# Two-layer transformer trunk: top-k latent attention, windowed attention, feed-forward blocks

A Trainium2 kernel in raw Bass, and a series of changes to it. Each change is traced through the code, then its result is given.

The kernel keeps the activations of 512 tokens on chip and streams weight slabs through the two slots of `raw`. The scalar engine copies each slab to a float32r high part, Pool subtracts to get the low part, and the tensor engine adds three products per tile in `mm3`. Layer A scores keys with an indexer, keeps the top 128 in `topk_round`, and runs its heads as a pipeline over steps `k`. Layer B runs windowed attention two heads at a time in `b_step`, and each layer ends in a gated feed-forward block. The code is hand-scheduled per engine, and only counted semaphores such as `lo_done`, `unit_done`, `qa_done` and `bneg_done` order the engines on the eight banks of `ps`.

## The inputs

The reference program's inputs, by name, type and shape:

~~~text
x: float32 [1, 512, 1024]
rel_bias: float32 [32, 16]
attn_norm: float32 [2, 1024]
ffn_norm: float32 [2, 1024]
final_norm: float32 [1024]
a_w_in: float32 [1, 1024, 2760]
a_latent_norm: float32 [1, 128]
a_w_uv: float32 [1, 16, 128, 64]
a_w_out: float32 [1, 1024, 1024]
b_w_in: float32 [1, 1024, 1280]
b_b_in: float32 [1, 1280]
b_sinks: float32 [1, 16]
b_w_out: float32 [1, 1024, 1024]
b_b_out: float32 [1, 1024]
ffn_w_gate_up: float32 [2, 1024, 5632]
ffn_w_down: float32 [2, 2816, 1024]
~~~

## The kernel

This version passes the check below. Parts that the changes do not touch are left out, as marked.

~~~python
from contextlib import ExitStack
import numpy as np
import concourse.bass as bass
from concourse import mybir
F32 = mybir.dt.float32
F32R = mybir.dt.float32r
ALU = mybir.AluOpType
ACT = mybir.ActivationFunctionType
P = 128
D = 1024
T = 512
DM = D // P
NB = T // P
FF = 2816
FT = FF // P
H = 16
R = 128
DH = 64
JI = 8
TOPK = 128
BUCKETS, MAX_DIST = 32, 128
EPS = 1e-6
BIG = 1e30
TAKEN = -3e38
A_CKV, A_QI, A_KI = H * R, H * R + R, H * R + R + JI * DH
OFF = [0, P, 3 * P, 6 * P]
CAUSAL = 10 * P
OFFB = [0, P, 3 * P, 5 * P]
WIN = 7 * P
C_ID, C_DUP, C_CAUSAL, C_WIN, C_HOT = 0, P, 2 * P, 3 * P, 5 * P
GLEN = 640
C_END = C_HOT + GLEN
# ... lines 33 to 36 left out
SLOT = 2048
KD = FT // 2
CUT_WIDE, CUT_DOWN = (1024, 2048), (768, KD * P)
def units_through(n):
    for s0, u0, per in ((S_D1, U_D1, 1), (S_F1, U_F1, 2), (S_BO, U_BO, 2), (S_BQ, U_BQ, 2),
                        (S_BK, U_BK, 2), (S_D0, U_D0, 1), (0, 0, 2)):
        if n >= s0:
            return u0 + per * (n - s0 + 1)
def held(engine, value):
    if isinstance(value, int):
        return value
    value = engine.snap(value)
    engine.to_reg(value)
    return value
Q_OF_STEP = {0: 3, 1: 4, 3: 5, 4: 6, 5: 7}
def is_down(n):
    return S_D0 <= n < S_BK or n >= S_D1
# ... lines 54 to 69 left out
def trunk(nc, x_in, rel_bias, par_in, a_w_in, a_w_uv, a_w_out, b_w_in, b_sinks, b_w_out,
          w_gate_up, w_down, consts, bias_row, bias_toep, out):
    ctx = ExitStack()
    with ctx:
        def sb(name, shape, dt=F32, where=ctx):
            return where.enter_context(nc.sbuf_tensor(name, shape, dt))
        def sem(name):
            return ctx.enter_context(nc.semaphore(name))
# ... lines 78 to 140 left out
        def v_slot(buf, h0, s):
            return buf[:, 1 - h0 // 8, s * T:(s + 1) * T]
        def v_pair(buf, h, s):
            at = s * T + (h % 8 // 2) * P
            return buf[:, 1 - h // 8, at:at + P]
        def own(h):
            return slice((h % 2) * DH, (h % 2) * DH + DH)
# ... lines 148 to 181 left out
        ps = ctx.enter_context(nc.psum_tensor("ps", [P, 8, T], F32))
# ... lines 183 to 186 left out
        G_ATTN, G_FFN, G_FINAL, B_IN, B_OUT, G_LAT = (0, 8), (16, 24), 32, 40, 50, 58
        GAIN = [G_ATTN[0], G_FFN[0], G_ATTN[1], G_FFN[1]]
# ... lines 189 to 241 left out
        TAB = 16
        def pieces(buf, n):
            if S_BQ <= n < S_BO:
                if buf is raw:
                    v = buf[:, n % 2, :].rearrange("p (k a j c) -> p a k j c", k=DM, a=2, j=2)
                else:
                    v = buf[:, n % 2, :].rearrange("p (k j a c) -> p a k j c", k=DM, a=2, j=2)
                return [v[:, a, :, :, :] for a in range(2)]
            cut = CUT_DOWN if is_down(n) else CUT_WIDE
            return [buf[:, n % 2, 0:cut[0]], buf[:, n % 2, cut[0]:cut[1]]]
        block = ctx.enter_context(nc.Block())
        @block.sync
        def _(sp):
            def slab(n, it, src):
                for dst, s in src(n % 2):
                    if n >= 2:
                        sp.wait_ge(lo_done, 2 * (n - 1) + 4 * it)
                    sp.dma_start(dst, s).then_inc(raw_full[n % 2], 16)
            def wide(w, c0):
                def src(slot):
                    v = raw[:, slot, :].rearrange("p (k n) -> p k n", k=DM)
                    g = w.rearrange("(k p) n -> p k n", p=P)
                    return [(v[:, 4 * i:4 * i + 4, :], g[:, 4 * i:4 * i + 4, bass.ds(c0, 256)])
                            for i in range(2)]
                return src
            def two_halves(w, c0, c1):
                def src(slot):
                    v = raw[:, slot, :].rearrange("p (k n) -> p k n", k=DM)
                    g = w.rearrange("(k p) n -> p k n", p=P)
                    return [(v[:, :, 0:P], g[:, :, bass.ds(c0, P)]),
                            (v[:, :, P:2 * P], g[:, :, bass.ds(c1, P)])]
                return src
            def down(w, c, m):
                def src(slot):
                    v = raw[:, slot, 0:KD * P].rearrange("p (k n) -> p k n", k=KD)
                    g = w.rearrange("(k p) n -> p k n", p=P)
                    return [(v[:, a:b, :], g[:, c * KD + a:c * KD + b, bass.ds(m * P, P)])
                            for a, b in ((0, 6), (6, KD))]
                return src
            def feed_forward(layer, s_gu, s_d):
                w = w_gate_up[layer]
                with sp.Fori(0, FT // 2) as i:
                    for v in range(2):
                        slab(s_gu + v, i, two_halves(w, (2 * i + v) * P, (2 * i + v) * P + FF))
                with sp.Fori(0, DM) as m:
                    for c in range(2):
                        slab(s_d + c, m, down(w_down[layer], c, m))
# ... lines 289 to 292 left out
            aw = a_w_in[0].rearrange("(k p) n -> p k n", p=P)
            sp.dma_start(r0[:, :, 0:DH + JI], aw[:, :, A_KI:A_KI + DH + JI]).then_inc(raw_full[0], 16)
            sp.dma_start(r0[:, :, P:2 * P], aw[:, :, A_CKV:A_CKV + R]).then_inc(raw_full[0], 16)
            slab(1, 0, wide(a_w_in[0], A_QI))
# ... lines 297 to 307 left out
            def toep_in(h):
                if h >= 2:
                    sp.wait_ge(neg_done, 4 * (h - 1))
                sp.dma_start(toep[:, h % 2, :], bias_toep[h]).then_inc(toep_full[h % 2], 16)
# ... lines 312 to 326 left out
            def pair_in(j):
                par = j % 2
                for a in range(2):
                    if j >= 2:
                        sp.wait_ge(bbias_done, 2 * (j - 1))
                    sp.dma_start(b_toep[:, par, a, :], bias_toep[j + a * (H // 2), :, T - 2 * P:T])\
                        .then_inc(btoep_full[par], 16)
            def bo_slab(n):
                v = raw[:, n % 2, :].rearrange("p (k n) -> p k n", k=DM)
                c0 = (n - S_BO) * 256
                for a in range(2):
                    sp.wait_ge(lo_done, 2 * (n - 1))
                    sp.dma_start(v[a * DH:(a + 1) * DH, :, :],
                                 b_w_out[0, a * 512:(a + 1) * 512, c0:c0 + 256]
                                 .rearrange("(k p) n -> p k n", p=DH)).then_inc(raw_full[n % 2], 16)
            pair_in(0)
            pair_in(1)
# ... lines 344 to 357 left out
            sp.wait_ge(out_done, 16 * NB)
        @block.gpsimd
        def _(pool):
            def split_lo_half(n, half, it=0):
                pool.wait_ge(hi_done, 2 * n + half + 1 + 4 * it)
                nc.gpsimd.tensor_tensor(pieces(w_lo, n)[half], pieces(raw, n)[half],
                                        pieces(w_hi, n)[half].bitcast(F32), ALU.subtract)\
                    .then_inc(lo_done, 1)
            def split_lo(n, it=0):
                for half in range(2):
                    split_lo_half(n, half, it)
            nc.gpsimd.memset(ones[:, :], 1.0).then_inc(set_up, 1)
            nc.gpsimd.memset(eps[:, :], EPS).then_inc(set_up, 1)
            nc.gpsimd.memset(ss[:, :], 0.0).then_inc(set_up, 1)
            nc.gpsimd.memset(raw[:, 0, :].rearrange("p (k n) -> p k n", k=DM)[:, :, DH + JI:P], 0.0)\
                .then_inc(set_up, 1)
            nc.gpsimd.memset(work[:, :], 0.0).then_inc(set_up, 1)
            pool.wait_ge(tab_in, TAB)
            pool.wait_ge(set_up, 5)
            for i in range(1, NB):
                d = OFF[i] - P + i * P
                nc.gpsimd.tensor_tensor(work[:, d:d + P], work[:, d:d + P], causal, ALU.subtract)\
                    .then_inc(acc_zero, 1)
            for n in range(S_A2 + 2):
                split_lo(n)
            def q_part(h):
                if h == 0:
                    pool.wait_ge(row_out, 16)
                pool.wait_ge(qh_done, h + 1)
                nc.gpsimd.tensor_tensor(q_lo[:, h, :], q_new[h % 2], q_hi[:, h, :].bitcast(F32),
                                        ALU.subtract).then_inc(ql_done, 1)
            for i in range(6):
                q_part(2 * i)
                q_part(2 * i + 1)
                split_lo(S_A2 + 2 + i)
                if i == 1:
                    pool.wait_ge(uvh_done, 1)
                    nc.gpsimd.tensor_tensor(uv_lo[:, :, :], uv_raw[:, :, :], uv_hi[:, :, :].bitcast(F32),
                                            ALU.subtract).then_inc(uvl_done, 1)
            for h in range(12, H):
                q_part(h)
            def normalise(h):
                par = h % 2
                pool.wait_ge(rinv_done, h + 1)
                for i in reversed(range(NB)):
                    at = prob[par][:, OFF[i]:OFF[i] + (i + 1) * P]
                    nc.gpsimd.tensor_scalar(at, at, rinv[:, par, i:i + 1], None, ALU.mult).then_inc(nrm_done, 1)
            for k in range(1, H + 1):
                normalise(k - 1)
                if k in (13, 14):
                    split_lo_half(S_AO, k - 13)
            for n in range(S_AO + 1, S_F0 + 2):
                split_lo(n)
            def feed_forward(s_gu, s_d):
                with pool.Fori(0, (FT - 2) // 2) as i:
                    for v in range(2):
                        split_lo(s_gu + 2 + v, i)
                split_lo(s_d)
                split_lo(s_d + 1)
                with pool.Fori(0, (2 * DM - 2) // 2) as i:
                    for v in range(2):
                        split_lo(s_d + 2 + v, i)
# ... lines 420 to 422 left out
            pool.wait_ge(unit_done, U_BK)
            nc.gpsimd.memset(v_hi[:, :, :, :].bitcast(F32), 0.0).then_inc(pad_done, 1)
            nc.gpsimd.memset(v_lo[:, :, :, :].bitcast(F32), 0.0).then_inc(pad_done, 1)
            split_lo(S_BQ + 1)
            for j in range(DM):
                par = j % 2
                pool.wait_ge(bqh_done, j + 1)
                nc.gpsimd.tensor_tensor(bq_lo[:, par, :], bq_raw[:, par, :],
                                        bq_hi[:, par, :].bitcast(F32), ALU.subtract).then_inc(bql_done, 1)
                for a in range(2):
                    if j >= 2:
                        pool.wait_ge(bneg_done, 8 * (j - 1))
                    pool.wait_ge(btoep_full[par], 32 * (j // 2 + 1))
                    nc.gpsimd.tensor_tensor(b_bm[:, par, a, :], b_toep[:, par, a, :], window, ALU.add)\
                        .then_inc(bbias_done, 1)
                if j in (0, 2, 5, 7):
                    split_lo(S_BQ + 2 + j // 2)
            for n in range(S_BO + 2, S_F1 + 2):
                split_lo(n)
            feed_forward(S_F1, S_D1)
        @block.tensor
        def _(pe):
            def mm3(dst, wh, wl, xh, xl, start, stop, **kw):
                nc.tensor.matmul(dst, wh, xh, start=start, stop=False, **kw)
                nc.tensor.matmul(dst, wh, xl, start=False, stop=False, **kw)
                return nc.tensor.matmul(dst, wl, xh, start=False, stop=stop, **kw)
            def tile(dst, n, it, col, ncol, rhs_hi, rhs_lo, k0=0, nk=DM, start=True, stop=True):
                second = 0 if S_BQ <= n < S_BO else (CUT_DOWN if nk == KD else CUT_WIDE)[0] // ncol
                for k in range(nk):
                    if col == 0 and k in (0, second):
                        pe.wait_ge(lo_done, 2 * n + 1 + (k >= second) + 4 * it)
                    c = k * ncol + col
                    last = mm3(dst, w_hi[:, n % 2, c:c + P], w_lo[:, n % 2, c:c + P],
                               rhs_hi(k0 + k), rhs_lo(k0 + k), start and k == 0, stop and k == nk - 1)
                last.then_inc(unit_done, 1)
            def first_tiles(dst, n, e):
                for k in range(DM):
                    if k in (0, CUT_WIDE[0] // 256):
                        pe.wait_ge(lo_done, 2 * n + 1 + (k > 0))
                    pe.wait_ge(xlo_done, DM * e + k + 1)
                    for u in range(2):
                        c = k * 256 + u * P
                        last = mm3(dst[u], w_hi[:, n % 2, c:c + P], w_lo[:, n % 2, c:c + P],
                                   xh(k), xl(k), k == 0, k == DM - 1)
                        if k == DM - 1:
                            last.then_inc(unit_done, 1)
            def xh(k):
                return xs_hi[:, k * T:(k + 1) * T]
            def xl(k):
                return xs_lo[:, k * T:(k + 1) * T]
            def norm_sum(e):
                pe.wait_ge(ss_done, DM * (e + 1))
                nc.tensor.matmul(ps[:, 6, :], ones[:, :], ss[:, :], start=True, stop=True).then_inc(ss_sum, 1)
            pe.wait_ge(tab_in, TAB)
            pe.wait_ge(small_in, 16)
            nc.tensor.transpose(ps[:, 7, 0:59], par_rows[:, :], ident[0:59, 0:59]).then_inc(par_t, 1)
            for m in range(DM):
                if m == 0:
# ... lines 481 to 488 left out
            pe.wait_ge(rel_one, 1)
            nc.tensor.matmul(ps[0:H, 5, :], rel_sb[:, :], hot[:, 0:T], start=True, stop=True).then_inc(g_mm, 1)
            nc.tensor.matmul(ps[0:H, 4, 0:GLEN - T], rel_sb[:, :], hot[:, T:GLEN], start=True, stop=True).then_inc(g_mm, 1)
            pe.wait_ge(x_new, 6)
            first_tiles((ps[:, 0, :], ps[:, 1, :]), 0, 0)
            pe.wait_ge(set_up, 3)
            norm_sum(0)
            tile(ps[:, 2, :], 1, 0, 0, 256, xh, xl)
            tile(ps[:, 3, :], 1, 0, P, 256, xh, xl)
            pe.wait_ge(kw_done, 2)
            nc.tensor.matmul(ps[:, 4, :], dup, kw[0:DH, :], start=True, stop=True).then_inc(ki_dup, 1)
            for i in range(1, NB):
                last = nc.tensor.transpose(ps[:, 7, i * JI:(i + 1) * JI], kw[DH:DH + JI, i * P:(i + 1) * P],
                                           ident[DH:DH + JI, DH:DH + JI])
            last.then_inc(w_tr, 1)
            pe.wait_ge(craw_done, 1)
            tile(ps[:, 0, :], 2, 0, 0, 256, xh, xl)
            tile(ps[:, 1, :], 2, 0, P, 256, xh, xl)
            pe.wait_ge(ki_l, 1)
            for i in range(1, NB):
                h = i - 1
                n = S_A2 + h // 2
                pe.wait_ge(qa_done, h + 1)
                pe.wait_ge(lo_done, 2 * n + 2)
                for j in range(JI):
                    d = h * JI + j
                    if d >= 4:
                        pe.wait_ge(relu_done, d - 3)
                    if d < 4:
                        pe.wait_ge(qi_l, d + 1)
                    r = slice(DH * (j % 2), DH * (j % 2) + DH)
                    mm3(ps[:, (d + 2) % 4, 0:(i + 1) * P], qi_hi[r, j // 2, i * P:(i + 1) * P],
                        qi_lo[r, j // 2, i * P:(i + 1) * P], ki_hi[r, 0:(i + 1) * P],
                        ki_lo[r, 0:(i + 1) * P], True, True).then_inc(dots, 1)
                    c = j * 256 + (h % 2) * P
                    last = mm3(ps[:, 4 + h % 2, :], w_hi[:, n % 2, c:c + P], w_lo[:, n % 2, c:c + P],
                               xh(j), xl(j), j == 0, j == DM - 1)
                last.then_inc(unit_done, 1)
            pe.wait_ge(csq_done, 1)
            nc.tensor.matmul(ps[:, 6, :], ones[:, :], sq[:, 0, :], start=True, stop=True).then_inc(css_sum, 1)
            pe.wait_ge(relu_done, 3 * JI)
            pe.wait_ge(qa_done, 4)
            tile(ps[:, 3, :], S_A2 + 1, 0, P, 256, xh, xl)
            def q_tile(v, i):
                pe.wait_ge(qa_done, 4 * i + v + 3)
                tile(ps[:, v, :], S_A2 + 2 + v // 2, i, (v % 2) * P, 256, xh, xl)
            with pe.Fori(0, 2) as i:
                for v in range(4):
                    q_tile(v, i)
            for v in range(3):
                q_tile(v, 2)
            tile(ps[:, 3, :], S_A2 + 7, 0, P, 256, xh, xl)
            def out_first(s0, hi, lo, done, ks, per=1):
                for k in ks:
                    pe.wait_ge(done, per * (k + 1))
                    pe.wait_ge(lo_done, 2 * s0 + 2)
                    for u in range(2):
                        c = k * 256 + u * P
                        last = mm3(ps[:, u, :], w_hi[:, s0 % 2, c:c + P], w_lo[:, s0 % 2, c:c + P],
                                   hi[:, k, :], lo[:, k, :], k == 0, k == DM - 1)
                        if k == DM - 1:
                            last.then_inc(unit_done, 1)
            def out_rest(s0, e, hi, lo):
                for m in range(2, DM):
                    if m >= 4:
                        pe.wait_ge(x_new, DM * e + m - 3)
                    tile(ps[:, m % 4, :], s0 + m // 2, 0, (m % 2) * P, 256,
                         lambda k: hi[:, k, :], lambda k: lo[:, k, :])
            def values(j):
# ... lines 558 to 563 left out
                mm3(ps[:, 4 + s, :], cT_hi[:, s * P:(s + 1) * P], cT_lo[:, s * P:(s + 1) * P],
                    uv_hi[:, h0:h0 + 8, :], uv_lo[:, h0:h0 + 8, :], True, True).then_inc(av_mm, 1)
            def logits(k):
                if k == 0:
# ... lines 568 to 625 left out
                def ff_tile(j, it=0):
                    for v in range(2):
                        if j >= 2:
                            pe.wait_ge((gate_done, up_done)[v], FT * layer + j - 1 + 2 * it)
                        tile(ps[:, 2 * (j % 2) + v, :], s_gu + j, it, v * P, 256, xh, xl)
# ... lines 631 to 637 left out
                def down_tile(m, it):
                    pe.wait_ge(x_new, DM * (e + 1) + m - 1 + 2 * it)
                    for c in range(2):
                        pe.wait_ge(al_done, FT * layer + KD * (c + 1))
                        tile(ps[:, 4 + m % 2, :], s_d + 2 * m + c, 2 * it, 0, P,
                             lambda k: act_hi[:, k, :], lambda k: act_lo[:, k, :],
                             k0=c * KD, nk=KD, start=c == 0, stop=c == 1)
                def y_turn(m, it):
                    pe.wait_ge(y_done, m + 2 * it + 1)
                    pe.wait_ge(y_copied, m + 2 * it + 1)
                    for t in range(NB):
                        last = nc.tensor.transpose(ps[:, m % 2, t * P:(t + 1) * P],
                                                   y_t[:, m % 2, t * P:(t + 1) * P], ident)
                    last.then_inc(y_tr, 1)
# ... lines 652 to 683 left out
            def b_turn(h2, a, k):
                par = k % 2
                for b in range(2):
                    pe.wait_ge(bnrm_done, 4 * (2 * h2 + a) + 3 + b)
                    if k >= 3 or a == 1:
                        pe.wait_ge(bptl_done, 4 * h2 + 2 * a - 1 + b)
                    for s in (2 * b, 2 * b + 1):
                        c0 = (s % 2) * 2 * P
                        own = OFFB[s] + (P if s else 0)
                        last = nc.tensor.transpose(ps[:, 5 + b, c0:c0 + P], b_prob[:, par, a, own:own + P], ident)
                        if s < NB - 1:
                            nxt = OFFB[s + 1]
                            last = nc.tensor.transpose(ps[:, 5 + b, c0 + P:c0 + 2 * P],
                                                       b_prob[:, par, a, nxt:nxt + P], ident)
                    last.then_inc(bpt_done, 1)
            b_project(2)
            pe.wait_ge(bkl_done, 1)
            pe.wait_ge(bqr_done, 2)
            def b_step(k):
                par = k % 2
                if 2 <= k < DM + 2:
                    h2 = k - 2
                    b_turn(h2, 0, k)
                for a in range(2):
                    if k < DM:
                        if a == 0:
                            pe.wait_ge(bql_done, k + 1)
                        r = slice(a * DH, (a + 1) * DH)
                        for b in range(2):
                            if k >= 1:
                                pe.wait_ge(bneg_done, 8 * (k - 1) + 4 * a + 2 * b + 2)
                            for i in (2 * b, 2 * b + 1):
                                n = P if i == 0 else 2 * P
                                c0 = (0, P, 0, 2 * P)[i]
                                k0 = max(i - 1, 0) * P
                                last = mm3(ps[:, 2 * a + b, c0:c0 + n], bq_hi[r, par, i * P:(i + 1) * P],
                                           bq_lo[r, par, i * P:(i + 1) * P], bk_hi[r, k0:k0 + n],
                                           bk_lo[r, k0:k0 + n], True, True)
                            last.then_inc(blg_done, 1)
                if 2 <= k < DM + 2:
                    b_turn(h2, 1, k)
                if k in Q_OF_STEP:
                    b_project(Q_OF_STEP[k])
                if k == DM:
                    pe.wait_ge(bneg_done, 8 * DM)
                if k >= DM:
                    out_first(S_BO, bo_hi, bo_lo, bol_done, range(2 * (k - DM) + 2, 2 * (k - DM) + 4))
                if 2 <= k < DM + 2:
                    for a in range(2):
                        for s in range(NB):
                            if s % 2 == 0:
# ... lines 735 to 737 left out
                            if a == 0 and s == 0 and k >= 3:
                                pe.wait_ge(bol_done, h2)
                            n = 2 * P if s < NB - 1 else P
                            last = mm3(ps[:, 7, s * P:s * P + n], v_hi[:, a, s, :], v_lo[:, a, s, :],
                                       bpt_hi[:, a, s * 2 * P:s * 2 * P + n], bpt_lo[:, a, s * 2 * P:s * 2 * P + n],
                                       a == 0 and s == 0, a == 1 and s == NB - 1, skip_group_check=True)
                    last.then_inc(bo_done, 1)
            for k in range(DM + 2):
                b_step(k)
                if k == DM - 1:
                    pe.wait_ge(bneg_done, 8 * DM - 4)
                    out_first(S_BO, bo_hi, bo_lo, bol_done, range(0, 2))
            out_first(S_BO, bo_hi, bo_lo, bol_done, range(6, DM))
# ... lines 751 to 758 left out
        def _(act):
            def split_hi(n, it=0, after=0):
                for half in range(2):
                    split_half(n, half, it, after)
            def split_half(n, half, it=0, after=0):
                if half == 0:
                    act.wait_ge(raw_full[n % 2], 32 * (n // 2 + 1) + 32 * it)
                    if n >= 2:
                        act.wait_ge(unit_done, after)
                nc.scalar.copy(pieces(w_hi, n)[half], pieces(raw, n)[half]).then_inc(hi_done, 1)
            def split_after(m, it=0):
                split_hi(m + 2, it, units_through(m) + (1 if is_down(m) else 2) * 2 * it)
# ... lines 771 to 783 left out
            def xs_hi_m(m):
                return xs_hi[:, bass.ds(m * T, T)]
            def norm(e):
                act.wait_ge(ss_sum, e + 1)
                nc.scalar.activation(std[:, :], ps[:, 6, :], ACT.Sqrt, bias=eps[:, 0:1], scale=1.0 / D)\
                    .then_inc(std_done, 1)
            def load_table(func):
                nc.scalar.activation(spare[:, 0:1], eps[:, :], func)
            for t in (1, 3):
                act.dma_start(x_tok[:, t, :], x_in[0, t * P:(t + 1) * P, :]).then_inc(x_in_s, 16)
                if t == 1:
                    act.dma_start(par_rows[:, :], par_in).then_inc(small_in, 16)
            act.dma_start(hot[:, :], consts[0:BUCKETS + 1, C_HOT:C_END]).then_inc(hot_in, 16)
            act.dma_start(rel_sb[0:BUCKETS, :], rel_bias).then_inc(hot_in, 16)
            act.wait_ge(set_up, 4)
            load_table(ACT.Sqrt)
            act.wait_ge(par_done, 1)
# ... lines 801 to 811 left out
            act.wait_ge(ki_dup, 1)
            nc.scalar.copy(ki_hi, ps[:, 4, :]).then_inc(ki_h, 1)
            for u in range(2):
                act.wait_ge(unit_done, u + 3)
                nc.scalar.copy(qi_hi[:, u, :], ps[:, 2 + u, :]).then_inc(qi_h, 1)
            split_after(1)
            for u in range(2):
                act.wait_ge(unit_done, u + 5)
                nc.scalar.copy(qi_hi[:, 2 + u, :], ps[:, u, :]).then_inc(qi_h, 1)
            split_after(2)
            def q_head(h):
                act.wait_ge(qa_done, h + 3)
                nc.scalar.copy(q_hi[:, h, :], q_new[h % 2]).then_inc(qh_done, 1)
# ... lines 825 to 827 left out
            for i in range(1, NB):
                for j in range(JI):
                    d = (i - 1) * JI + j
                    act.wait_ge(dots, d + 1)
                    if d >= 4:
                        act.wait_ge(acc_done, d - 3)
                    nc.scalar.activation(relu[:, d % 4, 0:(i + 1) * P], ps[:, (d + 2) % 4, 0:(i + 1) * P],
                                         ACT.Relu).then_inc(relu_done, 1)
                if i == 2:
                    split_after(S_A2)
# ... lines 838 to 845 left out
            act.wait_ge(uv_full, 16)
            act.wait_ge(acc_done, 3 * JI)
            nc.scalar.copy(uv_hi[:, :, :], uv_raw[:, :, :]).then_inc(uvh_done, 1)
            act.wait_ge(tab_in, TAB)
# ... lines 850 to 857 left out
            def value_hi(j):
                s, h0 = j % 4, 8 * (j // 4)
                act.wait_ge(av_mm, j + 1)
                nc.scalar.copy(v_slot(w_hi, h0, s), ps[:, 4 + s, :]).then_inc(av_h, 1)
            def split_late(n, half, heads):
                act.wait_ge(raw_full[n % 2], 32 * (n // 2 + 1))
                act.wait_ge(o_done, heads)
                nc.scalar.copy(pieces(w_hi, n)[half], pieces(raw, n)[half]).then_inc(hi_done, 1)
            def turned_hi(h):
                par = h % 2
                for t, (b, c0, n) in enumerate(((2, 7 * P, 3 * P), (1, 4 * P, 3 * P), (0, 0, 4 * P))):
                    act.wait_ge(pt_done, 3 * h + t + 1)
                    if h >= 2 and t == 0:
                        act.wait_ge(o_done, h - 1)
                    nc.scalar.copy(pt_hi[:, par, c0:c0 + n], ps[:, 3 + b, 0:n]).then_inc(pth_done, 1)
            def exponents(k):
                par = k % 2
                for i in range(NB):
                    at = prob[par][:, OFF[i]:OFF[i] + (i + 1) * P]
                    act.wait_ge(neg_done, 4 * k + i + 1)
                    nc.scalar.activation(at, at, ACT.Exp, bias=low[:, par, i:i + 1], scale=-1.0,
                                         accum_out=rsum[:, par, i:i + 1]).then_inc(exp_done, 1)
            def heads_hi(h):
                act.wait_ge(o_done, h + 1)
                nc.scalar.copy(oT_hi[own(h), h // 2, :], ps[own(h), 6 + h % 2, :]).then_inc(oTh_done, 1)
            for k in range(H + 3):
                if 2 <= k < H + 2:
                    turned_hi(k - 2)
                if k >= 4:
                    heads_hi(k - 4)
                if k < H:
                    exponents(k)
                if k < 2:
                    for j in range(4 * k, 4 * k + 4):
                        value_hi(j)
                if k in (12, 13):
                    split_late(S_AO, k - 12, 8)
            heads_hi(H - 1)
            for half in range(2):
                split_late(S_AO + 1, half, H)
            def out_proj(s0, e):
                with act.Fori(0, 2) as i:
                    for v in range(2):
                        split_after(s0 + v, i)
                        for u in range(2):
                            new_x(e, 2 * v + u + 4 * i, u, GAIN[e])
            def feed_forward(layer, e, s_gu, s_d):
                norm(e)
                load_table(ACT.Silu)
                def ff_tile(j, it=0):
# ... lines 908 to 921 left out
                def down_tile(m, it=0):
                    for c in range(2):
                        if s_d + 2 * m + c + 2 < S_END:
                            split_after(s_d + 2 * m + c, 2 * it)
                    if e + 1 < 4:
                        new_x(e + 1, m + 2 * it, m % 2, GAIN[e + 1])
                    else:
                        last_x(m, it)
# ... lines 930 to 952 left out
            def y_copy(m, par):
                n0 = held(act, m + 1)
                act.wait_ge(tab_in, TAB)
                act.wait_ge(y_tr, n0)
                nc.scalar.copy(y_tok[:, :, bass.ds(m * P, P)],
                               ps[:, par, :].rearrange("p (t c) -> p t c", t=NB)).then_inc(y_copied, 1)
# ... lines 959 to 968 left out
            act.wait_ge(kvb_done, 1)
            nc.scalar.copy(bk_hi[:, :], kv[:, 0, :]).then_inc(bkh_done, 1)
            act.wait_ge(nqb_done, 1)
            def b_bias(u):
                act.wait_ge(bqr_done, u + 1)
                nc.scalar.activation(bq_raw[:, u % 2, :], bq_raw[:, u % 2, :], ACT.Identity,
                                     bias=nq_bias[:, u:u + 1]).then_inc(bqa_done, 1)
            def b_q(j):
                if j >= 2:
                    act.wait_ge(blg_done, 4 * (j - 1))
                act.wait_ge(bqa_done, j + 1)
                nc.scalar.copy(bq_hi[:, j % 2, :], bq_raw[:, j % 2, :]).then_inc(bqh_done, 1)
            b_bias(0)
            b_q(0)
# ... lines 983 to 992 left out
            def b_step(k):
# ... lines 994 to 1009 left out
                for a in range(2):
                    if k < DM:
                        for i in range(NB):
                            n = P if i == 0 else 2 * P
                            at = b_prob[:, par, a, OFFB[i]:OFFB[i] + n]
                            act.wait_ge(bneg_done, 8 * k + 4 * a + i + 1)
                            nc.scalar.activation(at, at, ACT.Exp, bias=b_low[:, par, a, i:i + 1], scale=-1.0,
                                                 accum_out=b_rsum[:, par, a, i:i + 1])
# ... lines 1018 to 1037 left out
        def _(dve):
            def lo_part(dst, src, hi, done):
                nc.vector.tensor_tensor(dst, src, hi, ALU.subtract).then_inc(done, 1)
            def new_x(e, m, par, gain=None):
                c = DM * e + m
# ... lines 1043 to 1052 left out
            def norm(e):
                dve.wait_ge(std_done, e + 1)
                nc.vector.reciprocal(rstd[:, :], std[:, :]).then_inc(rstd_done, 1)
                nc.vector.memset(ss[:, :], 0.0).then_inc(ss_zero, 1)
                dve.wait_ge(rstd_done, e + 1)
                dve.wait_ge(ss_zero, e + 1)
            nc.vector.memset(rel_sb[BUCKETS:BUCKETS + 1, :], 1.0).then_inc(rel_one, 1)
            nc.vector.memset(rsum[:, :, :], 0.0).then_inc(qa_done, 2)
            nc.vector.memset(top8[:, :, :], 0.0).then_inc(topk, 1)
# ... lines 1062 to 1076 left out
            nc.vector.tensor_copy(g_sb[:, T:GLEN], ps[0:H, 4, 0:GLEN - T]).then_inc(g_done, 1)
            dve.wait_ge(set_up, 3)
            for m in range(DM):
                dve.wait_ge(sq_done, m + 1)
# ... lines 1081 to 1084 left out
            dve.wait_ge(unit_done, 1)
            nc.vector.tensor_tensor(kw[0:DH, :], ps[0:DH, 0, :], rstd[0:DH, :], ALU.mult).then_inc(kw_done, 1)
            nc.vector.tensor_copy(kw[DH:DH + JI, :], ps[DH:DH + JI, 0, :]).then_inc(kw_done, 1)
            dve.wait_ge(unit_done, 2)
            nc.vector.tensor_tensor(c_raw, ps[:, 1, :], rstd[:, :], ALU.mult).then_inc(craw_done, 1)
# ... lines 1090 to 1097 left out
            def q_scale(h, bank, par):
                dve.wait_ge(unit_done, U_A2 + 1 + h)
                if not (isinstance(h, int) and h < 2):
                    dve.wait_ge(ql_done, h - 1)
                nc.vector.scalar_tensor_tensor(q_new[par], ps[:, bank, :], -float(R) ** -0.5, rstd[:, :],
                                               ALU.mult, ALU.mult).then_inc(qa_done, 1)
            def topk_round(r):
                for i in range(1, NB):
                    n0 = held(dve, 6 * r + 1)
                    dve.wait_ge(acc_done, 3 * JI)
                    dve.wait_ge(topk, n0)
                    nc.vector.max(top8[:, i - 1, :], work[:, OFF[i] - P:OFF[i] - P + (i + 1) * P])\
                        .then_inc(topk, 1)
                for i in range(1, NB):
                    row = work[:, OFF[i] - P:OFF[i] - P + (i + 1) * P]
                    n0 = held(dve, 6 * r + 1 + i)
                    dve.wait_ge(acc_done, 3 * JI)
                    dve.wait_ge(topk, n0)
                    nc.vector.match_replace(out=row, in_to_replace=top8[:, i - 1, :], in_values=row,
# ... lines 1117 to 1119 left out
            for i in range(1, NB):
                n = (i + 1) * P
                row = work[:, OFF[i] - P:OFF[i] - P + n]
                for j in range(JI):
                    d = (i - 1) * JI + j
                    dve.wait_ge(relu_done, d + 1)
                    if j:
                        dve.wait_ge(acc_done, d)
# ... lines 1128 to 1157 left out
            def lowest(k):
                par = k % 2
                if k == 0:
                    dve.wait_ge(ql_done, H - 1)
                dve.wait_ge(toep_full[par], 16 * (k // 2 + 1))
                for i in range(NB):
                    n = (i + 1) * P
                    b, c0 = ((0, 0), (0, P), (1, 0), (2, 0))[i]
                    dve.wait_ge(lg_done, 3 * k + b + 1)
                    nc.vector.tensor_tensor_reduce(
                        out=prob[par][:, OFF[i]:OFF[i] + n], in0=ps[:, b, c0:c0 + n],
                        in1=toep[:, par, T - n:T], scale=1.0, scalar=3e38, op0=ALU.add, op1=ALU.min,
                        accum_out=low[:, par, i:i + 1]).then_inc(neg_done, 1)
            def value_lo(j):
                s, h0 = j % 4, 8 * (j // 4)
                dve.wait_ge(av_h, j + 1)
                lo_part(v_slot(w_lo, h0, s), ps[:, 4 + s, :], v_slot(w_hi, h0, s).bitcast(F32), av_l)
            def turned_lo(h):
                par = h % 2
                for t, (b, c0, n) in enumerate(((2, 7 * P, 3 * P), (1, 4 * P, 3 * P), (0, 0, 4 * P))):
                    dve.wait_ge(pth_done, 3 * h + t + 1)
                    lo_part(pt_lo[:, par, c0:c0 + n], ps[:, 3 + b, 0:n],
                            pt_hi[:, par, c0:c0 + n].bitcast(F32), ptl_done)
            def heads_lo(h):
                dve.wait_ge(oTh_done, h + 1)
                lo_part(oT_lo[own(h), h // 2, :], ps[own(h), 6 + h % 2, :],
                        oT_hi[own(h), h // 2, :].bitcast(F32), oTl_done)
            def invert(h):
                dve.wait_ge(exp_done, 4 * h + 4)
                nc.vector.reciprocal(rinv[:, h % 2, :], rsum[:, h % 2, :]).then_inc(rinv_done, 1)
            for k in range(H + 3):
                if 1 <= k <= H:
                    invert(k - 1)
                if k >= 4:
                    heads_lo(k - 4)
                if 2 <= k < H + 2:
                    turned_lo(k - 2)
                if k < H:
                    lowest(k)
                if k < 2:
                    for j in range(4 * k, 4 * k + 4):
                        value_lo(j)
            heads_lo(H - 1)
            def out_proj(u0, e, bias):
                with dve.Fori(0, 2) as i:
                    for v in range(4):
                        m = v + 4 * i
                        dve.wait_ge(unit_done, u0 + 1 + m)
                        if bias is None:
                            nc.vector.tensor_tensor(x[:, m, :], ps[:, v, :], x[:, m, :], ALU.add)\
                                .then_inc(x_new, 1)
                        else:
                            nc.vector.scalar_tensor_tensor(x[:, m, :], ps[:, v, :],
                                                           params[:, bass.ds(bias + m, 1)], x[:, m, :],
                                                           ALU.add, ALU.add).then_inc(x_new, 1)
                        new_x(e, m, v % 2, GAIN[e])
# ... lines 1214 to 1256 left out
            def b_scale(u):
                dve.wait_ge(unit_done, U_BQ + 1 + u)
                if u < 2:
                    dve.wait_ge(kvb_done, u + 1)
                else:
                    dve.wait_ge(bql_done, u - 1)
                nc.vector.scalar_tensor_tensor(bq_raw[:, u % 2, :], ps[:, 2 + u if u < 2 else 4, :],
                                               -float(DH) ** -0.5, rstd[:, :], ALU.mult, ALU.mult)\
                    .then_inc(bqr_done, 1)
# ... lines 1266 to 1273 left out
            def b_step(k):
# ... lines 1275 to 1285 left out
                def lo_heads(a):
                    for b, n in enumerate((4 * P, 3 * P)):
                        c0 = b * 4 * P
                        dve.wait_ge(bpth_done, 4 * (k - 2) + 2 * a + b + 1)
                        lo_part(bpt_lo[:, a, c0:c0 + n], ps[:, 5 + b, 0:n],
                                bpt_hi[:, a, c0:c0 + n].bitcast(F32), bptl_done)
                if 2 <= k < DM + 2:
                    lo_heads(0)
                for a in range(2):
                    if k < DM:
                        for i in range(NB):
                            n = P if i == 0 else 2 * P
                            c0 = (0, P, 0, 2 * P)[i]
                            dve.wait_ge(blg_done, 4 * k + 2 * a + i // 2 + 1)
                            dve.wait_ge(bbias_done, 2 * k + a + 1)
                            dve.wait_ge(bsink2_done, 4 * k + 4)
                            if k >= 2:
                                dve.wait_ge(bpt_done, 4 * (k - 2) + 2 * a + 2)
                            nc.vector.tensor_tensor_reduce(
                                out=b_prob[:, par, a, OFFB[i]:OFFB[i] + n], in0=ps[:, 2 * a + i // 2, c0:c0 + n],
                                in1=b_bm[:, par, a, 2 * P - n:2 * P], scale=1.0, scalar=nsink2[:, par, a:a + 1],
                                op0=ALU.add, op1=ALU.min, accum_out=b_low[:, par, a, i:i + 1])\
                                .then_inc(bneg_done, 1)
                if 2 <= k < DM + 2:
                    lo_heads(1)
                for a in range(2):
# ... lines 1312 to 1341 left out
_INS = ['x', 'rel_bias', 'parameter_rows', 'a_w_in', 'a_w_uv', 'a_w_out', 'b_w_in', 'b_sinks', 'b_w_out',
        'ffn_w_gate_up', 'ffn_w_down']
def parameter_rows(attn_norm, ffn_norm, final_norm, a_latent_norm, b_b_in, b_b_out):
    q_bias = b_b_in[0, :D].reshape(2, DM, DH).swapaxes(0, 1)
    return np.concatenate([np.reshape(v, (-1, P)) for v in
                           (attn_norm, ffn_norm, final_norm, q_bias, b_b_in[0, D:], b_b_out, a_latent_norm)])
def kernel(**inputs):
# ... lines 1349 to 1354 left out
    for name in _INS:
        a = np.ascontiguousarray(inputs[name])
        arrays[f"in_{name}"] = a
        args.append(nc.dram_tensor(f"in_{name}", a.shape, F32, kind="ExternalInput").ap())
    arrays["in_tables"] = tables()
    args.append(nc.dram_tensor("in_tables", (P, C_END), F32, kind="ExternalInput").ap())
    args.append(nc.dram_tensor("bias_row", (H, GLEN), F32, kind="Internal").ap())
    args.append(nc.dram_tensor("bias_toep", (H, P, T), F32, kind="Internal").ap())
    args.append(nc.dram_tensor("out_x", (1, T, D), F32, kind="ExternalOutput").ap())
# ... lines 1364 to 1367 left out
~~~

## The check

Each version is built for the chip and then run in the instruction-level simulator with its race detector on. The run must end, and the outputs must be finite and agree with the reference within bounds. A version can fail by a data race (a PSUM bank conflict among them), a semaphore race, a deadlock, NaN or inf, wrong values, a read of memory that it has not written, or a refusal by the build. The simulator fills memory that was never written with NaN and refuses most reads of bytes that still belong to an earlier tile.

## Change 1, to the kernel above

~~~diff
--- before.py
+++ after.py
@@ -446,6 +446,11 @@
                 nc.tensor.matmul(dst, wh, xh, start=start, stop=False, **kw)
                 nc.tensor.matmul(dst, wh, xl, start=False, stop=False, **kw)
                 return nc.tensor.matmul(dst, wl, xh, start=False, stop=stop, **kw)
+            def mm3_two(dst, wh, wl, xh, xl):
+                for w, x, first, end in ((wh, xh, True, False), (wh, xl, False, False), (wl, xh, False, True)):
+                    for u in range(2):
+                        last = nc.tensor.matmul(dst[u], w[u], x[u], start=first, stop=end)
+                return last
             def tile(dst, n, it, col, ncol, rhs_hi, rhs_lo, k0=0, nk=DM, start=True, stop=True):
                 second = 0 if S_BQ <= n < S_BO else (CUT_DOWN if nk == KD else CUT_WIDE)[0] // ncol
                 for k in range(nk):
@@ -510,19 +515,22 @@
                 n = S_A2 + h // 2
                 pe.wait_ge(qa_done, h + 1)
                 pe.wait_ge(lo_done, 2 * n + 2)
-                for j in range(JI):
+                for j in range(0, JI, 2):
                     d = h * JI + j
                     if d >= 4:
-                        pe.wait_ge(relu_done, d - 3)
+                        pe.wait_ge(relu_done, d - 2)
                     if d < 4:
-                        pe.wait_ge(qi_l, d + 1)
-                    r = slice(DH * (j % 2), DH * (j % 2) + DH)
-                    mm3(ps[:, (d + 2) % 4, 0:(i + 1) * P], qi_hi[r, j // 2, i * P:(i + 1) * P],
-                        qi_lo[r, j // 2, i * P:(i + 1) * P], ki_hi[r, 0:(i + 1) * P],
-                        ki_lo[r, 0:(i + 1) * P], True, True).then_inc(dots, 1)
-                    c = j * 256 + (h % 2) * P
-                    last = mm3(ps[:, 4 + h % 2, :], w_hi[:, n % 2, c:c + P], w_lo[:, n % 2, c:c + P],
-                               xh(j), xl(j), j == 0, j == DM - 1)
+                        pe.wait_ge(qi_l, d + 2)
+                    r = (slice(0, DH), slice(DH, P))
+                    n_keys = (i + 1) * P
+                    mm3_two([ps[:, (d + u + 2) % 4, 0:n_keys] for u in range(2)],
+                            [qi_hi[q, j // 2, i * P:(i + 1) * P] for q in r],
+                            [qi_lo[q, j // 2, i * P:(i + 1) * P] for q in r],
+                            [ki_hi[q, 0:n_keys] for q in r], [ki_lo[q, 0:n_keys] for q in r]).then_inc(dots, 2)
+                    for k in (j, j + 1):
+                        c = k * 256 + (h % 2) * P
+                        last = mm3(ps[:, 4 + h % 2, :], w_hi[:, n % 2, c:c + P], w_lo[:, n % 2, c:c + P],
+                                   xh(k), xl(k), k == 0, k == DM - 1)
                 last.then_inc(unit_done, 1)
             pe.wait_ge(csq_done, 1)
             nc.tensor.matmul(ps[:, 6, :], ones[:, :], sq[:, 0, :], start=True, stop=True).then_inc(css_sum, 1)
~~~

The indexer dots on the tensor engine are issued two at a time through `mm3_two`, their matmuls interleaved over the two partition halves, with one wait and one `dots` increment per pair. Two things are to be checked: whether the `relu_done` and `qi_l` waits before a pair cover both `ps` banks it writes, and whether the `dots` increment of 2 comes only after both dots are complete.

Dot `d` goes to bank `(d + 2) % 4`, so a pair with even `d` rewrites the banks of dots `d - 4` and `d - 3`. The scalar engine, a strict FIFO, reads each bank and adds one by `ACT.Relu).then_inc(relu_done, 1)`, so dot `d - 3` is count `d - 2`. That is what `pe.wait_ge(relu_done, d - 2)` asks, and that dot belongs to a pair already issued. The pairs at `d` = 0 and 2 ask `qi_l` for 2 and 4, the values that single dots 1 and 3 asked for. Both banks are covered.

In `mm3_two` the last of six matmuls is the third pass for `u` = 1. The Trainium skill's TensorE page states that matmuls complete in program order, so `.then_inc(dots, 2)` follows both dots. Their banks differ, so neither `start=first` clears the other's bits. After a pair `dots` stands at `d + 2`; the scalar waits `d + 1` for each dot, and an even count never reaches that before its pair is complete.

Verdict: it passes the check.

Result: the version passed the check.

## Change 2, on top of change 1

~~~diff
--- before.py
+++ after.py
@@ -386,15 +386,18 @@
                 pool.wait_ge(qh_done, h + 1)
                 nc.gpsimd.tensor_tensor(q_lo[:, h, :], q_new[h % 2], q_hi[:, h, :].bitcast(F32),
                                         ALU.subtract).then_inc(ql_done, 1)
-            for i in range(6):
-                q_part(2 * i)
+            split_lo(S_A2 + 2)
+            for h in range(3):
+                q_part(h)
+            for i in range(1, 6):
+                split_lo(S_A2 + 2 + i)
                 q_part(2 * i + 1)
-                split_lo(S_A2 + 2 + i)
-                if i == 1:
+                q_part(2 * i + 2)
+                if i == 2:
                     pool.wait_ge(uvh_done, 1)
                     nc.gpsimd.tensor_tensor(uv_lo[:, :, :], uv_raw[:, :, :], uv_hi[:, :, :].bitcast(F32),
                                             ALU.subtract).then_inc(uvl_done, 1)
-            for h in range(12, H):
+            for h in range(13, H):
                 q_part(h)
             def normalise(h):
                 par = h % 2
@@ -543,9 +546,8 @@
             with pe.Fori(0, 2) as i:
                 for v in range(4):
                     q_tile(v, i)
-            for v in range(3):
+            for v in range(4):
                 q_tile(v, 2)
-            tile(ps[:, 3, :], S_A2 + 7, 0, P, 256, xh, xl)
             def out_first(s0, hi, lo, done, ks, per=1):
                 for k in ks:
                     pe.wait_ge(done, per * (k + 1))
@@ -891,16 +893,15 @@
             for k in range(H + 3):
                 if 2 <= k < H + 2:
                     turned_hi(k - 2)
-                if k >= 4:
-                    heads_hi(k - 4)
                 if k < H:
                     exponents(k)
+                if k >= 3:
+                    heads_hi(k - 3)
                 if k < 2:
                     for j in range(4 * k, 4 * k + 4):
                         value_hi(j)
                 if k in (12, 13):
                     split_late(S_AO, k - 12, 8)
-            heads_hi(H - 1)
             for half in range(2):
                 split_late(S_AO + 1, half, H)
             def out_proj(s0, e):
@@ -1196,16 +1197,15 @@
             for k in range(H + 3):
                 if 1 <= k <= H:
                     invert(k - 1)
-                if k >= 4:
-                    heads_lo(k - 4)
                 if 2 <= k < H + 2:
                     turned_lo(k - 2)
                 if k < H:
                     lowest(k)
+                if k >= 3:
+                    heads_lo(k - 3)
                 if k < 2:
                     for j in range(4 * k, 4 * k + 4):
                         value_lo(j)
-            heads_lo(H - 1)
             def out_proj(u0, e, bias):
                 with dve.Fori(0, 2) as i:
                     for v in range(4):
@@ -1304,7 +1304,7 @@
                         for i in range(NB):
                             n = P if i == 0 else 2 * P
                             c0 = (0, P, 0, 2 * P)[i]
-                            dve.wait_ge(blg_done, 4 * k + 2 * a + i // 2 + 1)
+                            dve.wait_ge(blg_done, 4 * k + 2 * (i // 2) + 2)
                             dve.wait_ge(bbias_done, 2 * k + a + 1)
                             dve.wait_ge(bsink2_done, 4 * k + 4)
                             if k >= 2:
~~~

Pool's `split_lo` and `q_part` are reordered, the last tile goes through `q_tile`, `heads_hi` and `heads_lo` move to `k - 3`, and the vector engine's `blg_done` threshold changes. Two things are to be checked: whether every wait in the new orders is met by work that does not depend on the waiter, and whether the `blg_done` waits passed before each `ps` read cover that read's logits.

`split_lo(S_A2 + 2)` needs the tiles of heads 0 and 1, which use no `ql_done`. For `i` from 1, `split_lo(S_A2 + 2 + i)` needs tiles up to head 2i + 1. `q_tile` for head h waits for `q_scale(h - 4)`, here at most `ql_done` 2i - 4; Pool has given 2i + 1. `q_part(2 * i + 2)` needs `ql_done` 2i + 1 and slab `S_A2 + 1 + i`, both done. `q_tile(3, 2)` asks `qa_done` for 14: two from a memset and heads 0 to 11, so bank 3 is read.

`heads_lo(k - 3)` follows `lowest(k)`, so `exponents(k)` ahead of `heads_hi(k - 3)` is not held up, and both turned halves of head `k - 3` date from step `k - 1`. No wait feeds itself.

The tensor engine adds to `blg_done` in the order (a, b) = (0,0), (0,1), (1,0), (1,1). For `a` = 0 the vector engine waits `4k + 2`, then `4k + 4`. Its `a` = 1 reads come after that `4k + 4`, so all four banks are covered, and the logits for `a` = 1 ask only for `bneg_done` of step `k - 1`.

Verdict: it passes the check.

Result: the version passed the check.

## Change 3, on top of change 2

~~~diff
--- before.py
+++ after.py
@@ -714,22 +714,21 @@
                 if 2 <= k < DM + 2:
                     h2 = k - 2
                     b_turn(h2, 0, k)
-                for a in range(2):
-                    if k < DM:
-                        if a == 0:
-                            pe.wait_ge(bql_done, k + 1)
-                        r = slice(a * DH, (a + 1) * DH)
-                        for b in range(2):
-                            if k >= 1:
-                                pe.wait_ge(bneg_done, 8 * (k - 1) + 4 * a + 2 * b + 2)
-                            for i in (2 * b, 2 * b + 1):
-                                n = P if i == 0 else 2 * P
-                                c0 = (0, P, 0, 2 * P)[i]
-                                k0 = max(i - 1, 0) * P
-                                last = mm3(ps[:, 2 * a + b, c0:c0 + n], bq_hi[r, par, i * P:(i + 1) * P],
-                                           bq_lo[r, par, i * P:(i + 1) * P], bk_hi[r, k0:k0 + n],
-                                           bk_lo[r, k0:k0 + n], True, True)
-                            last.then_inc(blg_done, 1)
+                if k < DM:
+                    pe.wait_ge(bql_done, k + 1)
+                    r = (slice(0, DH), slice(DH, P))
+                    for b in range(2):
+                        if k >= 1:
+                            pe.wait_ge(bneg_done, 8 * (k - 1) + 4 + 2 * b + 2)
+                        for i in (2 * b, 2 * b + 1):
+                            n = P if i == 0 else 2 * P
+                            c0 = (0, P, 0, 2 * P)[i]
+                            k0 = max(i - 1, 0) * P
+                            last = mm3_two([ps[:, 2 * a + b, c0:c0 + n] for a in range(2)],
+                                           [bq_hi[q, par, i * P:(i + 1) * P] for q in r],
+                                           [bq_lo[q, par, i * P:(i + 1) * P] for q in r],
+                                           [bk_hi[q, k0:k0 + n] for q in r], [bk_lo[q, k0:k0 + n] for q in r])
+                        last.then_inc(blg_done, 2)
                 if 2 <= k < DM + 2:
                     b_turn(h2, 1, k)
                 if k in Q_OF_STEP:
~~~

The logits in the tensor engine's `b_step` are issued for both values of `a` at once through `mm3_two`, with one `bneg_done` wait and one `blg_done` increment of 2 per `b`. Two things are to be checked: whether the `bneg_done` wait covers the last reads of both `ps` banks being rewritten, and whether each `blg_done` count the vector engine awaits stands for the banks it then reads.

The vector engine reads the logits with `a` outside and `i` inside, one `bneg_done` per read. In step `k - 1`, bank 0 is finished at `8(k - 1) + 2` and bank 2 at `8(k - 1) + 6`; banks 1 and 3 at `8(k - 1) + 4` and `8(k - 1) + 8`. The pair for `b` = 0 writes banks 0 and 2 after a wait of `8(k - 1) + 6`, and the pair for `b` = 1 writes banks 1 and 3 after `8(k - 1) + 8`. Each threshold is the later of its two banks. The `bpt_done` waits of those reads are met by `b_turn` calls of step `k - 1`, ahead of these logits in the tensor queue.

`last.then_inc(blg_done, 2)` sits on the final matmul for `b`, and matmuls complete in program order. So `4k + 2` stands for banks 0 and 2, `4k + 4` for 1 and 3. The vector engine asks `4 * k + 2 * (i // 2) + 2` before reading bank `2 * a + i // 2`: `4k + 2` for `i` = 0 and 1, `4k + 4` for `i` = 2 and 3, under either `a`. Every read has its own bank's count.

Verdict: it passes the check.

Result: the version passed the check.
